# A change to a kernel

A Trainium2 kernel in Tile. Each change is traced through the code before it is run; then its result is given, and at the end why.

## The inputs

From the reference program:

~~~python
D_MODEL = 1024
BATCH = 1
SEQ = 512
DEPTH = 2
CHUNK = 64
N_EVEN = (DEPTH + 1) // 2
N_ODD = DEPTH // 2
D_FF = 2816
DEEPNORM_ALPHA = (2 * DEPTH) ** 0.25
DEEPNORM_BETA = (8 * DEPTH) ** -0.25
LN_EPS = 1e-5
NEG_INF = -1e30
ATT_HEAD_DIM = 64
ATT_WIDTH = 3 * D_MODEL // 4
ATT_HEADS = ATT_WIDTH // ATT_HEAD_DIM
N_PREV_CHUNKS = 8
N_BAND = N_PREV_CHUNKS + 1
REL_CLIP = 128
SSM_WIDTH = D_MODEL - ATT_WIDTH
SSM_GROUP = 16
SSM_GROUPS = SSM_WIDTH // SSM_GROUP
SSM_STATE = 64
DT_MIN = 1e-3
DT_MAX = 1e-1
POOL_WINDOWS = (2, 4, 8, 16)
POOL_WIDTH = D_MODEL // 2
POOL_GROUP = POOL_WIDTH // len(POOL_WINDOWS)
SGU_WIDTH = D_MODEL - POOL_WIDTH
SGU_CHUNK = 128
SGU_HEADS = 4
SGU_HEAD_DIM = SGU_WIDTH // SGU_HEADS
AB_IN = 3 * ATT_WIDTH + SSM_WIDTH
CD_IN = POOL_WIDTH + 2 * SGU_WIDTH
kernel_name = 'hybrid_chunk_causal_encoder'
_first_inputs = setup_inputs
_narrow_inputs = setup_inputs
~~~

The reference program's inputs, by name, type and shape:

~~~text
x: float32 [1, 512, 1024]
ln_g: float32 [2, 3, 1024]
ln_b: float32 [2, 3, 1024]
ffn_w_gate: float32 [2, 2, 1024, 2816]
ffn_w_up: float32 [2, 2, 1024, 2816]
ffn_w_down: float32 [2, 2, 2816, 1024]
ab_w_in: float32 [1, 1024, 2560]
ab_w_out: float32 [1, 1024, 1024]
att_rel_bias: float32 [1, 12, 257]
ssm_a_re: float32 [1, 16, 64]
ssm_a_im: float32 [1, 16, 64]
ssm_log_dt: float32 [1, 16]
ssm_b_re: float32 [1, 16, 64, 16]
ssm_b_im: float32 [1, 16, 64, 16]
ssm_c_re: float32 [1, 16, 16, 64]
ssm_c_im: float32 [1, 16, 16, 64]
ssm_d: float32 [1, 256]
ssm_w_glu: float32 [1, 256, 256]
ssm_b_glu: float32 [1, 256]
cd_w_in: float32 [1, 1024, 1536]
cd_w_out: float32 [1, 1024, 1024]
pool_w: float32 [1, 4, 128, 128]
pool_scale: float32 [1, 512]
sgu_ln_g: float32 [1, 512]
sgu_ln_b: float32 [1, 512]
sgu_w_s: float32 [1, 4, 128, 128]
sgu_b_s: float32 [1, 4, 128]
~~~

## The kernel

This version passes the check below. Parts that the changes do not touch are left out, as marked.

~~~python
import math
from contextlib import contextmanager
from functools import partial
import concourse.bass as bass
import concourse.tile as tile
from concourse import mybir
from concourse.masks import make_identity
from concourse._compat import with_exitstack
F32 = mybir.dt.float32
F32R = mybir.dt.float32r
I32 = mybir.dt.int32
AF = mybir.ActivationFunctionType
ALU = mybir.AluOpType
P = 128
SEQ = 512
D = 1024
NT = SEQ // P
NK = D // P
# ... lines 19 to 23 left out
G = 16
GH = 16
SCH = 8
NC = SEQ // SCH
ALPHA = float(4 ** 0.25)
EPS = 1e-5
RAW = 4
# ... lines 31 to 44 left out
class Trunk:
    def __init__(self, ctx, tc):
# ... lines 47 to 59 left out
        self.ps = ctx.enter_context(tc.tile_pool(name="psum", bufs=8, space=bass.MemoryType.PSUM))
        self.pending, self.mid = [], []
        self.got, self.coming = [], []
        self.dram = ctx.enter_context(tc.tile_pool(name="dram", bufs=1, space=bass.MemoryType.DRAM))
    @contextmanager
    def as_written(self, *engines, after=()):
# ... lines 66 to 68 left out
        start = next(k for k in reversed(range(len(ins))) if ins[k] is last) + 1
# ... lines 70 to 76 left out
    def split(self, src, hi, lo, scale=1.0):
        nc = self.nc
        nc.scalar.activation(out=hi, in_=src, func=AF.Copy, scale=scale)
        if isinstance(scale, float) and scale == 1.0:
            nc.vector.tensor_tensor(out=lo, in0=src, in1=hi.bitcast(F32), op=ALU.subtract)
        else:
            nc.vector.scalar_tensor_tensor(out=lo, in0=src, scalar=scale, in1=hi.bitcast(F32),
                                           op0=ALU.mult, op1=ALU.subtract)
    def load(self, ap, shape):
        if self.got:
            return self.got.pop(0)
        return self.halves(self.fetch(ap, shape), shape)
    def fetch(self, ap, shape):
        raw = self.w.tile([P] + shape, F32, tag="raw", name="raw", bufs=RAW)
        self.nc.sync.dma_start(raw, ap)
        return raw
    def hi_lo(self, shape):
        return [self.w.tile([P] + shape, F32R, tag=n, name=n) for n in ("whi", "wlo")]
    def halves(self, raw, shape):
        hi, lo = self.hi_lo(shape)
        self.split(raw, hi, lo)
        return hi, lo
    def load_next(self):
        if self.coming:
            self.got, got = [], self.got
            got.append(self.load(*self.coming.pop(0)))
            self.got = got
    def mm3(self, ps, ah, al, bh, bl, start, stop, onto=False):
        mm = partial(self.nc.tensor.matmul, skip_group_check=onto)
        mm(ps, ah, bh, start=start, stop=False)
        mm(ps, ah, bl, start=False, stop=False)
        mm(ps, al, bh, start=False, stop=stop)
    def to_xt(self, t, src, hs=(0, 1)):
        for h in hs:
# ... lines 111 to 113 left out
                self.nc.tensor.transpose(p[:, j * P:(j + 1) * P], src[:, k * P:(k + 1) * P], self.ident)
            pv = p.rearrange("p (j c) -> p j c", j=4)
            self.split(pv, self.xh[:, 4 * h:4 * h + 4, t * P:(t + 1) * P],
                       self.xl[:, 4 * h:4 * h + 4, t * P:(t + 1) * P])
    def rstd(self, var, scale, eps):
        nc = self.nc
        v = self.sm.tile([P, 2], F32, name="rs")
# ... lines 121 to 131 stand in the diff
            self.add_to(z[:, h * 512:(h + 1) * 512], p, yscale, s[:, h:h + 1])
        self.ln_rest(t, z, s, (p0, p1), g, b, out, spill, keep)
    def add_to(self, zz, p, scale, total=None):
        self.nc.vector.scalar_tensor_tensor(out=zz, in0=p, scalar=scale, in1=zz, op0=ALU.mult, op1=ALU.add,
                                            **({} if total is None else {"accum_out": total}))
    def ln_rest(self, t, z, s, junk, g, b, out=None, spill=None, keep=False):
        nc = self.nc
        nmu = s[:, 2:3]
        nc.vector.scalar_tensor_tensor(out=nmu, in0=s[:, 0:1], scalar=s[:, 1:2], in1=self.cst[:, 1:2],
                                       op0=ALU.add, op1=ALU.mult)
# ... lines 142 to 148 stand in the diff
        if out is not None:
            for h in range(2):
                c = slice(h * 512, h * 512 + 512)
                nc.vector.scalar_tensor_tensor(out=n[:, c], in0=n[:, c], scalar=rs, in1=b[:, c], op0=ALU.mult, op1=ALU.add)
                nc.sync.dma_start(out[:, c], n[:, c])
            return
        nc.vector.scalar_tensor_tensor(out=n, in0=n, scalar=rs, in1=b, op0=ALU.mult, op1=ALU.add)
        def finish():
            self.to_xt(t, n)
            to = n if spill is not None and not keep else z
            nc.scalar.activation(out=to, in_=n, func=AF.Copy, scale=ALPHA)
            if spill is not None:
                nc.sync.dma_start(spill[t], to)
# ... lines 162 to 165 left out
    def cols(self, bks, stat, a=0, b=SEQ):
        for k in range(NK):
            if k == NK // 2 and self.mid:
                self.mid.pop()()
            for bk, f in bks:
                hi, lo = stat(k, f)
                self.mm3(bk[:, a:b], hi, lo, self.xh[:, k, a:b], self.xl[:, k, a:b], k == 0, k == NK - 1)
    def load_x(self, x, xt):
        w, sync = self.coming, self.nc.sync.dma_start
        def ask(t, h):
            c = slice(512 * h, 512 * h + 512)
            sync(xt[t][:, c], x[t * P:(t + 1) * P, c])
        raw = []
        for h in range(2):
            raw.append(self.fetch(*w[h]))
            ask(0, h)
            ask(1, h)
        bk = self.bank()
        for i in range(WARM):
            self.nc.tensor.transpose(bk[:, 0:P], self.ident, self.ident)
        order = mybir.EngineType.Activation, mybir.EngineType.DVE
        self.got = [self.hi_lo(w[i][1]) for i in range(4)]
        with self.as_written(*order):
            self.split(raw[0], *self.got[0])
            for t in range(2):
                self.to_xt(t, xt[t], (0,))
        ins = self.nc.cur_bb.bb.instructions
        last = [next(i for i in reversed(ins) if i.engine == e) for e in order]
        half = next(i for i in reversed(ins) if i.engine == mybir.EngineType.PE)
        n = len(ins)
        raw.append(self.fetch(*w[2]))
        sync(xt[2], x[2 * P:3 * P])
        raw.append(self.fetch(*w[3]))
        sync(xt[3], x[3 * P:4 * P])
# ... lines 200 to 202 left out
        got = list(self.got)
        def rest():
            with self.as_written(*order, after=last):
                self.split(raw[1], *got[1])
                for t in range(2):
                    self.to_xt(t, xt[t], (1,))
                for i in (2, 3):
                    self.split(raw[i], *got[i])
        self.mid = [rest]
        for t in range(2, NT):
            self.pending.append(lambda t=t: self.to_xt(t, xt[t]))
    def gated(self, fg, wg, wu, keep=1):
        bk, jobs = {}, []
        for m, W in enumerate((wg, wu)):
            Wv = W.rearrange("(k p) f -> p k f", p=P)
            for f in range(2):
                bk[m, f] = self.bank()
            wt = [self.load(Wv[:, kh * 4:kh * 4 + 4, fg * 256:fg * 256 + 256], [4, 256]) for kh in range(2)]
            jobs.append(([(bk[m, f], f) for f in range(2)],
                         lambda k, f, wt=wt: [w[:, k % 4, f * P:f * P + P] for w in wt[k // 4]]))
            if not self.pending:
                self.cols(*jobs.pop())
        if jobs:
            self.cols(*jobs[0], 0, 256)
            self.flush(keep)
            self.mid = [self.flush] if self.pending else []
            self.cols(*jobs[1], 0, 256)
            for m in range(2):
                self.cols(*jobs[m], 256, SEQ)
        return bk
    def plain(self, bk, at, tiles):
        for f in range(2):
# ... lines 235 to 254 stand in the diff
        tq = [pool.tile([P, 2, 4, 256], F32R, tag=f"t{i}", name=f"t{i}") for i in range(4)]
        def whole(out, i, j):
            q = [x[:, 4 * i:4 * i + 4, 256 * j:256 * j + 256].bitcast(F32) for x in (self.xh, self.xl)]
            tt(out=out, in0=q[0], in1=q[1], op=ALU.add)
        def minus(out, a, b):
            tt(out=out, in0=a, in1=b, op=ALU.subtract)
        def keep(i, src):
            self.split(src, tq[i][:, 0], tq[i][:, 1])
# ... lines 263 to 277 left out
    def gated7(self, fg, wg, wu, tq, at, hb, tile):
        tt, act = self.nc.vector.tensor_tensor, self.nc.scalar.activation
        shape = [4, 256]
        X, Y, V, Z = (self.bank() for _ in range(4))
        a11, a12, a21, a22 = (self.fetch(W.rearrange("(k p) f -> p k f", p=P)[:, 4 * kh:4 * kh + 4, fg * 256:fg * 256 + 256],
                                         shape) for W in (wg, wu) for kh in range(2))
        def xq(i, j):
            return [x[:, 4 * i:4 * i + 4, 256 * j:256 * j + 256] for x in (self.xh, self.xl)]
        def part(bk, w, b, start=True):
            for r in range(2):
                for k in range(4):
                    c = slice((1 - r) * P, (2 - r) * P)
                    self.mm3(bk[:, r * 256:r * 256 + 256], w[0][:, k, c], w[1][:, k, c], b[0][:, k], b[1][:, k],
                             start and r == k == 0, k == 3, True)
        w1 = self.halves(a11, shape)
        w2 = self.halves(a12, shape)
        s1 = tile("b11", shape)
        tt(out=s1, in0=a21, in1=a22, op=ALU.add)
        w5 = self.halves(s1, shape)
        part(X, w1, xq(0, 0))
        g = [at.tile([P, SEQ], F32, name="th") for _ in range(2)]
        act(out=g[0], in_=X, func=AF.Copy)
        tt(out=a21, in0=a11, in1=a21, op=ALU.subtract)
        tt(out=a11, in0=s1, in1=a11, op=ALU.subtract)
        w6 = self.halves(a11, shape)
        part(Y, w2, xq(1, 0))
        tt(out=a12, in0=a12, in1=a11, op=ALU.subtract)
        w3 = self.halves(a12, shape)
        part(V, w5, [tq[0][:, i] for i in range(2)])
        tt(out=g[0], in0=g[0], in1=Y, op=ALU.add)
        act(out=g[0], in_=g[0], func=AF.Silu)
        flat = hb.rearrange("p q c -> p (q c)")
        act(out=flat[:, 768:1280], in_=V, func=AF.Copy)
        w4 = self.halves(a22, shape)
        part(X, w6, [tq[1][:, i] for i in range(2)], False)
        act(out=g[1], in_=X, func=AF.Copy)
        w7 = self.halves(a21, shape)
        part(V, w3, xq(1, 1), False)
        tt(out=g[1], in0=g[1], in1=V, op=ALU.add)
        act(out=g[1], in_=g[1], func=AF.Silu)
        part(Z, w4, [tq[3][:, i] for i in range(2)])
        act(out=flat[:, 0:512], in_=Z, func=AF.Copy)
        part(X, w7, [tq[2][:, i] for i in range(2)], False)
        def two(x):
            return x.rearrange("p (r c) -> p r c", r=2)
        tt(out=hb[:, 0:2], in0=two(X), in1=hb[:, 0:2], op=ALU.subtract)
        tt(out=hb[:, 2::5], in0=two(X), in1=hb[:, 3:5], op=ALU.add)
        for h, u in enumerate((hb[:, 0:2], hb[:, 2::5])):
            tt(out=u, in0=u, in1=two(g[h]), op=ALU.mult)
    def seven(self, js, slots, xt, wd, tile):
        nc = self.nc
        tt = nc.vector.tensor_tensor
        wv = wd.rearrange("(j two p) d -> two p j d", two=2, p=P)
        b11, b12, b21, b22 = (wv[i][:, :, c:c + 512] for i in range(2) for c in (0, 512))
        units = [js[i:i + 2] for i in range(0, len(js), 2)]
        Y, Z, X, V = ([self.bank() for _ in range(2)] for _ in range(4))
        def part(b, banks, u, w, start, stop, onto=False):
            hi, lo = w
# ... lines 336 to 342 stand in the diff
                self.add_to(xt[2 * half + t][:, col * 512:col * 512 + 512], banks[t], scale)
        held = []
        for u in units:
            shape, rows = [len(u), 512], slice(u[0], u[-1] + 1)
            at_end = u is units[0], u is units[-1]
            w11, w12 = (tile(n, shape) for n in ("b11", "b12"))
            w21 = self.fetch(b21[:, rows], shape)
            p2 = self.halves(w21, shape)
            nc.sync.dma_start(w11, b11[:, rows])
            p1 = self.halves(w11, shape)
            nc.sync.dma_start(w12, b12[:, rows])
            w22 = self.fetch(b22[:, rows], shape)
            t1 = self.w.tile([P] + shape, F32, tag="raw", name="raw", bufs=RAW)
            tt(out=t1, in0=w11, in1=w12, op=ALU.add)
            tt(out=w12, in0=w12, in1=w22, op=ALU.add)
            tt(out=w11, in0=w11, in1=w12, op=ALU.add)
            tt(out=w21, in0=w21, in1=w11, op=ALU.add)
            q4 = self.halves(w21, shape)
            q5 = self.halves(t1, shape)
            part(0, Y, u, p2, *at_end)
            part(2, Z, u, q4, *at_end)
            part(1, X, u, p1, *at_end)
            part(3, V, u, q5, *at_end)
            held.append((u, shape, rows, w11, w12))
        take(Y, 0, 0, 0.5)
        take(Z, 1, 0, 0.5)
        take(X, 0, 0, 0.5)
        take(V, 1, 1, 0.5)
        for u, shape, rows, w11, w12 in held:
            part(4, X, u, self.halves(w11, shape), False, u is units[-1], True)
        take(X, 0, 1, -0.5)
        for u, shape, rows, w11, w12 in held:
            part(6, V, u, self.load(b22[:, rows], shape), False, u is units[-1], True)
        take(V, 0, 1, 0.5)
        for u, shape, rows, w11, w12 in held:
            part(5, X, u, self.halves(w12, shape), False, u is units[-1], True)
        take(X, 1, 1, -0.5)
        take(X, 1, 0, 0.5)
    def usual(self, Fs, act, wd, res, each, keep=None):
# ... lines 382 to 388 stand in the diff
            for t in range(NT):
                part(F, t, hi, lo)
        kept = [(keep or self.load)(wd[F * P:F * P + P], [D]) for F in Fs[-res:]]
        each = each()
        next(each)
        for t in range(NT):
            for h in range(2):
                for r in range(res):
                    part(Fs[-res + r], t, *kept[r], hs=(h,))
                self.flush(1)
            each.send((t, bk[t]))
    def ffn1(self, wg, wu, wd, g_ap, b_ap, spill, fetch, side, cut=5, n7=3, res=4):
        nc, tc = self.nc, self.tc
        n0 = NF // 2 - n7
# ... lines 403 to 409 stand in the diff
                with tc.tile_pool(name="act0", bufs=1, reuse_waits="tile") as a0:
                    act = {f: tiles(a0, f) for f in range(2 * cut)}
                    act.update(last)
                    steps = iter(())
                    for fg in range(n0):
                        if fg == 1:
                            steps = side([a0.tile([P, 2048], F32R if i == LATE - 1 else F32, name=f"side{i}")
                                          for i in range(LATE)])
                        if fg:
                            for _ in zip(range(S5STEPS[fg - 1]), steps):
                                pass
                        self.plain(self.gated(fg, wg, wu, 0), at, [act[2 * fg], act[2 * fg + 1]])
                    for _ in steps:
                        pass
                    xt = fetch()
                    def add():
                        t, p = yield
                        while True:
                            for h in range(2):
                                self.add_to(xt[t][:, h * 512:h * 512 + 512], p[h], 0.5)
                            t, p = yield
                    self.usual(range(2 * cut), act, wd, res, add)
# ... lines 432 to 446 stand in the diff
                        self.load_next()
# ... lines 448 to 491 stand in the diff
                        xt = fetch()
                    if fg + 1 in first:
                        self.seven(list(range(first[first.index(fg + 1) - 1], fg + 1)), slots, xt, wd, held)
            n = [0]
            def keep(rows, shape):
                n[0] += 1
                if n[0] % 2 == 0:
                    return self.load(rows, shape)
                w = [held(i, shape, F32R) for i in ("b11", "b12")]
                self.split(self.fetch(rows, shape), *w)
                return w
            def norm():
                g, b = self.ln_params(g_ap, b_ap, ap, "t0")
                t, p = yield
                while True:
                    if t < NT - 1:
                        self.load_next()
# ... lines 509 to 515 stand in the diff
        ba = []
        def part(bk, t, c, h, hi, lo, i):
            sh, sl = stat[c]
            self.mm3(bk, sh[:, t * P:t * P + P], sl[:, t * P:t * P + P], hi, lo, i == 0, i == 7)
        def fetch(grp, h):
            raw = Wv[:, grp[0]:grp[1] + 1, h * 512:h * 512 + 512]
            return self.load(raw, [2, 512])
        nxt = fetch(groups[0], 0)
        yield
        for gi, grp in enumerate(groups):
            hi, lo = nxt
            if gi == 0:
                ba += [self.bank() for _ in range(NT)]
            for i, c in enumerate(grp):
                for t in range(NT):
                    part(ba[t], t, c, 0, hi[:, i], lo[:, i], gi * 2 + i)
                    if i == 1 and t == 0 and gi < 3:
# ... lines 533 to 539 stand in the diff
                hi, lo = kept[gi]
                for i, c in enumerate(grp):
                    part(bb, t, c, 1, hi[:, i], lo[:, i], gi * 2 + i)
                if gi == 1:
                    self.flush(1)
            if t >= NT - 2:
                self.load_next()
            self.ln_tile(t, get_z(t), ba[t], bb, 1.0, g, b, None, spill)
# ... lines 548 to 554 left out
    def vexp(self, x, xc, kf, p):
# ... lines 556 to 559 left out
        ts(out=kf, in0=kf, scalar1=MAGIC, scalar2=None, op0=ALU.subtract)
        stt(out=xc, in0=kf, scalar=-LN2_HI, in1=xc, op0=ALU.mult, op1=ALU.add)
        stt(out=xc, in0=kf, scalar=-LN2_LO, in1=xc, op0=ALU.mult, op1=ALU.add)
        ts(out=p, in0=xc, scalar1=1.0 / math.factorial(8), scalar2=None, op0=ALU.mult)
        for i in range(7, 0, -1):
            stt(out=p, in0=p, scalar=1.0 / math.factorial(i), in1=xc, op0=ALU.add, op1=ALU.mult)
# ... lines 566 to 569 left out
    def s5_prepare(self, pk_ap, slots):
# ... lines 571 to 574 left out
        self.s5d = {n: self.dram.tile([P, G * P], F32, name="s5" + n) for n in ("bh", "bl", "ch", "cl", "th", "tl")}
        self.s5r = [self.dram.tile([P, G * NC], F32, name=f"s5r{i}") for i in range(2)]
        self.us_d = self.dram.tile([SEQ, G * GH], F32, name="us_d")
        tt, ts, stt = nc.vector.tensor_tensor, nc.vector.tensor_scalar, nc.vector.scalar_tensor_tensor
        free = [[t, 0] for t in slots[:-1]]
        def take(*shape):
            n = math.prod(shape)
# ... lines 582 to 591 left out
        are, aim, ldt = (pk[:, i * G:(i + 1) * G] for i in range(3))
# ... lines 593 to 610 left out
        tt(out=m, in0=dt, in1=are, op=ALU.mult)
# ... lines 612 to 614 left out
        tt(out=r, in0=dt, in1=aim, op=ALU.mult)
# ... lines 616 to 621 left out
        tt(out=x2, in0=r, in1=r, op=ALU.mult)
# ... lines 623 to 642 left out
        tt(out=PR[:, :, 1:2], in0=mg.unsqueeze(2), in1=cn.unsqueeze(2), op=ALU.mult)
        tt(out=PI[:, :, 1:2], in0=mg.unsqueeze(2), in1=sn.unsqueeze(2), op=ALU.mult)
# ... lines 645 to 667 left out
        tt(out=den, in0=are, in1=are, op=ALU.mult)
        tt(out=t1, in0=aim, in1=aim, op=ALU.mult)
        tt(out=den, in0=den, in1=t1, op=ALU.add)
        nc.vector.reciprocal(out=den, in_=den)
        tt(out=cr, in0=nr, in1=are, op=ALU.mult)
        tt(out=t1, in0=ni, in1=aim, op=ALU.mult)
        tt(out=cr, in0=cr, in1=t1, op=ALU.add)
        tt(out=cr, in0=cr, in1=den, op=ALU.mult)
        tt(out=ci, in0=ni, in1=are, op=ALU.mult)
        tt(out=t1, in0=nr, in1=aim, op=ALU.mult)
        tt(out=ci, in0=ci, in1=t1, op=ALU.subtract)
        tt(out=ci, in0=ci, in1=den, op=ALU.mult)
        crb = cr.unsqueeze(2).to_broadcast([P, G, GH])
        cib = ci.unsqueeze(2).to_broadcast([P, G, GH])
        V = take(G, GH)
        W = take(G, GH)
        X = take(G, GH)
        z = take(G, GH)
        ts(out=X, in0=bsw, scalar1=sgn, scalar2=None, op0=ALU.mult)
        tt(out=V, in0=bst, in1=crb, op=ALU.mult)
        tt(out=z, in0=X, in1=cib, op=ALU.mult)
        tt(out=V, in0=V, in1=z, op=ALU.subtract)
        tt(out=W, in0=X, in1=crb, op=ALU.mult)
        tt(out=z, in0=bst, in1=cib, op=ALU.mult)
# ... lines 692 to 700 left out
        tt(out=t1, in0=mg, in1=mg, op=ALU.mult)
        tt(out=t2, in0=t1, in1=t1, op=ALU.mult)
        tt(out=self.mag8, in0=t2, in1=t2, op=ALU.mult)
        for _ in range(3):
# ... lines 705 to 758 left out
    def mix_ab(self, W, Wout, rel, wglu, g_ap, b_ap, xspill, spill):
        nc, tc = self.nc, self.tc
        Wv = W.rearrange("(k p) f -> p k f", p=P)
        tt, ts, stt = nc.vector.tensor_tensor, nc.vector.tensor_scalar, nc.vector.scalar_tensor_tensor
        with tc.tile_pool(name="m1", bufs=1, reuse_waits="tile") as m1, \
                tc.tile_pool(name="m2", bufs=2, reuse_waits="tile") as m2:
# ... lines 765 to 779 left out
            def values(r, tiles):
# ... lines 781 to 783 left out
                for t in tiles:
                    bk = self.bank()
                    for k in range(NK):
                        hi, lo = weights[f"v{r}"][k // 4]
# ... lines 788 to 796 left out
            def qk(p, out):
                for nm, sc in (("q", -0.125), ("k", 1.0)):
                    hi, lo = weights[nm + str(p)][0]
# ... lines 800 to 819 left out
            def scores(p, q_h, q_l, k_h, k_l, pr):
                pr += [m2.tile([P, 1280], F32, tag="pr", name="pr") for _ in range(2)]
                sums = [self.sm.tile([P, 4], F32, name="sums") for _ in range(2)]
                mx = [self.sm.tile([P, 4], F32, name="mx") for _ in range(2)]
                for tiles in ((0, 1), (2,), (3,)):
                    banks = [self.bank() for _ in range(2)]
# ... lines 826 to 845 left out
                    for h in range(2):
                        sm = sums[h][:, tiles[0]:tiles[-1] + 1]
                        nc.vector.reciprocal(out=sm, in_=sm)
                        for i in tiles:
                            pi = pr[h][:, off[i]:off[i] + (i + 1) * P]
                            nc.scalar.activation(out=pi, in_=pi, func=AF.Copy, scale=sums[h][:, i:i + 1])
# ... lines 852 to 856 left out
                for _ in range(NSLOTS - 11):
                    yield
            yf = [None]
            def weigh(n, pr):
                p, h = n // 2, n % 2
                if h == 0:
                    yf[0] = m1.tile([P, SEQ], F32, tag="yf", name="yf")
                tmp = m1.tile([P, SEQ], F32, tag="ytmp", name="ytmp")
# ... lines 865 to 871 left out
                for parts in (((0, 0, 512),), ((1, 0, 384),), ((2, 0, 256), (3, 256, 128))):
# ... lines 873 to 876 left out
                    for j, o, w in parts:
                        for i in range(j, NT):
                            nc.tensor.transpose(bk[:, n:n + P], pr[:, off[i] + j * P:off[i] + (j + 1) * P], self.ident)
                            n += P
                    ph = m2.tile([P, SEQ], F32R, tag="ph", name="ph")
                    pl = m2.tile([P, SEQ], F32R, tag="pl", name="pl")
                    self.split(bk[:, :n], ph[:, :n], pl[:, :n])
# ... lines 884 to 888 left out
                mine, other = slice(64 * h, 64 * h + 64), slice(64 - 64 * h, 128 - 64 * h)
                nc.scalar.activation(out=tmp[mine], in_=pv[other], func=AF.Copy)
                tt(out=yf[0][mine], in0=pv[mine], in1=tmp[mine], op=ALU.add)
                if h == 1:
                    y = m1.tile([P, 2, SEQ], F32R, tag="vy", name=f"y{p}", bufs=6)
                    self.split(yf[0], y[:, 0], y[:, 1])
                    stat[p] = (y[:, 0], y[:, 1])
                yield
            def s5_in(tiles):
                hl = weights["us"]
                for t in tiles:
                    bk = self.bank()
                    for k in range(NK):
                        hi, lo = hl[k // 4]
                        self.mm3(bk[:, 0:256], self.xh[:, k, t * P:t * P + P], self.xl[:, k, t * P:t * P + P],
                                 hi[:, k % 4], lo[:, k % 4], k == 0, k == NK - 1)
                    ut = m1.tile([P, 256], F32, tag="tg", name="ut", bufs=2)
# ... lines 906 to 912 stand in the diff
                                      self.us_d.rearrange("(c t) d -> c t d", t=SCH)[:, :, j * P:(j + 1) * P])
                nc.scalar.activation(out=z, in_=zt.rearrange("c t (g h) -> c g t h", h=GH), func=AF.Copy)
                yield
                yield
                uv, lv = (x.rearrange("p (j g) c -> p g j c", j=2) for x in (uh, ul))
                for q in range(2):
# ... lines 919 to 922 left out
                    qs = slice(4 * q, 4 * q + 4)
                    self.split(bk.rearrange("p (g j c) -> p g j c", j=2, c=NC), uv[:, qs], lv[:, qs])
                    yield
            def s5_s():
                sh = m1.tile([P, G, NC], F32R, tag="ssh", name="ssh")
                sl = m1.tile([P, G, NC], F32R, tag="ssl", name="ssl")
                for x in (sh, sl):
                    nc.gpsimd.memset(x.bitcast(F32)[:, :, 0:1], 0.0)
                return sh, sl
            def mats(name, gc, tags=None):
                out = []
                for i, x in enumerate("hl"):
                    if tags:
                        t = m1.tile([P, 4, P], F32R, tag=tags[i], name="st" + x)
                    else:
                        t = m2.tile([P, 4, P], F32R, tag="st" + x, name="st" + x)
# ... lines 939 to 942 left out
            def s5_state(j, uh, ul, sh, sl):
                gs = slice(8 * j, 8 * j + 8)
                rc = m1.tile([P, 512], F32, tag="rc", name="rc")
                rs = m1.tile([P, 512], F32, tag="rs", name="rs")
# ... lines 947 to 950 left out
                for q in range(2):
                    bh, bl = m[q]
                    for i in range(4):
                        g = 4 * q + i
                        self.mm3(bk[:, g * NC:(g + 1) * NC], bh[:, i], bl[:, i], uh[:, 8 * j + g], ul[:, 8 * j + g],
# ... lines 956 to 958 left out
                a, b, c = (m1.tile([P, 512], F32, tag="t" + x, name="t" + x) for x in "abc")
                yield
                top, bot = slice(0, 64), slice(64, 128)
# ... lines 962 to 969 left out
                yield from rotate(bk, a, b, ALU.subtract)
# ... lines 971 to 1003 left out
            def s5_turn(z, gth, banks):
                for q in range(2):
# ... lines 1006 to 1009 left out
                    banks.append(src)
                    views = [x.rearrange("p j (c t) -> p t j c", t=SCH)[:, 4 * q:4 * q + 4] for x in gth]
                    self.split(src, *views)
                    yield
            def s5_glu(gh, gl, banks):
                hi, lo = weights["glu"]
                yh = m1.tile([P, 2, SEQ], F32R, tag="ssh", name="ybh")
                yl = m1.tile([P, 2, SEQ], F32R, tag="ssl", name="ybl")
                for j in range(2):
                    bk = self.bank()
                    for k in range(2):
                        self.mm3(bk, hi[:, k, j * P:(j + 1) * P], lo[:, k, j * P:(j + 1) * P], gh[:, k], gl[:, k],
# ... lines 1022 to 1024 left out
                    th = m1.tile([P, 512], F32, tag="tg", name="th5", bufs=2)
                    nc.scalar.activation(out=th, in_=bk, func=AF.Tanh, scale=0.25, bias=self.bg[:, j:j + 1])
                    tv = th.rearrange("p (c t) -> p t c", t=SCH)
                    for q in range(2):
                        tq = tv[:, 4 * q:4 * q + 4]
                        stt(out=tq, in0=tq, scalar=1.0, in1=banks[q][:, :, j], op0=ALU.add, op1=ALU.mult)
                    self.split(th, yh[:, j], yl[:, j], 0.25)
                    stat[6 + j] = (yh[:, j], yl[:, j])
                    yield
            stat = [None] * 8
            def every(g):
                for _ in g:
# ... lines 1037 to 1050 left out
            u = [m1.tile([P, G, NC], F32R, tag=t, name=t) for t in ("uh", "ul")]
# ... lines 1052 to 1056 left out
            for i, _ in enumerate(qk(0, cur)):
                if i == 13:
                    next(su)
            every(su)
            every(values(0, (3,)))
            ask_qk(0, 1)
            def get_z(t):
# ... lines 1064 to 1070 stand in the diff
                    ss.extend(s5_s())
                    yield from s5_state(0, *u, *ss)
                    yield from values(1, (0, 1))
                if p == 1:
                    yield from s5_state(1, *u, *ss)
                    yield from values(1, (2, 3))
                    ask_out(0, 0)
                if p == 2:
                    ys.append(m1.tile([P, SCH, P], F32, tag="sz", name="sz"))
# ... lines 1080 to 1084 left out
                if p == 4:
                    yield from values(2, (2, 3))
                    gth.extend(m1.tile([P, 2, SEQ], F32R, tag=t, name="g" + t) for t in ("uh", "ul"))
                    yield from s5_turn(ys[0], gth, banks)
                    glu.append(s5_glu(*gth, banks))
                    for _ in range(2):
                        next(glu[0])
                        yield
                    next(proj)
                    yield
                if p == 5:
                    yield from glu[0]
                    for _ in zip(range(28), proj):
# ... lines 1098 to 1104 left out
            def ask_glu():
                weights["glu"] = self.load(wglu.rearrange("(k p) f -> p k f", p=P), [2, 256])
            ahead[4, 5] = (ask_glu,)
            def pair(p, cur):
                pr = []
                yield from scores(p, *cur, pr)
                a, b = (weigh(2 * p + h, pr[h]) for h in range(2))
                for _ in range(3):
                    next(a)
                    yield
                for _ in range(2):
# ... lines 1116 to 1118 left out
                for _ in b:
                    yield
            with self.as_written(mybir.EngineType.PE):
                for p in range(NPAIR):
# ... lines 1123 to 1126 left out
                    for _ in pair(p, cur):
# ... lines 1128 to 1141 left out
    def mix_cd(self, W, Wout, pool_w, pool_s, ln2, wsT, b_s, xt, g_ap, b_ap):
        nc, tc = self.nc, self.tc
        Wv = W.rearrange("(k p) f -> p k f", p=P)
        tt, ts, stt = nc.vector.tensor_tensor, nc.vector.tensor_scalar, nc.vector.scalar_tensor_tensor
        PAD = 16
        with tc.tile_pool(name="n1", bufs=1, reuse_waits="tile") as n1, \
                tc.tile_pool(name="n2", bufs=2, reuse_waits="tile") as n2:
            wv = [self.load(Wv[:, kq * 2:kq * 2 + 2, 1024:1536], [2, 512]) for kq in range(4)]
            bks = [self.bank() for _ in range(NT)]
            for t in range(NT):
                if t >= 2:
                    self.flush(NT - 1 - t)
                for k in range(NK):
                    hi, lo = wv[k // 2]
# ... lines 1156 to 1195 left out
            stat = []
            def cols(c0):
                hi, lo = self.load(Wv[:, :, c0:c0 + P], [NK, P])
# ... lines 1199 to 1203 left out
            def pool_in(g, bk):
                w = 2 << g
                a = pad[0]
                nc.scalar.activation(out=a[:, PAD:], in_=bk, func=AF.Copy)
                cur = a
                for i in range(g + 1):
                    d = 1 << i
                    nx = pad[1 + i % 2]
                    tt(out=nx[:, PAD:], in0=cur[:, PAD:], in1=cur[:, PAD - d:PAD + SEQ - d], op=ALU.add)
                    cur = nx
                m = n2.tile([P, SEQ], F32, tag="pm", name="pm")
                stt(out=m[:, w - 1:], in0=cur[:, PAD + w - 1:], scalar=1.0 / w, in1=a[:, PAD + w - 1:],
                    op0=ALU.mult, op1=ALU.subtract)
                tt(out=m[:, 0:w - 1], in0=cur[:, PAD:PAD + w - 1], in1=inv[:, 0:w - 1], op=ALU.mult)
                tt(out=m[:, 0:w - 1], in0=m[:, 0:w - 1], in1=a[:, PAD:PAD + w - 1], op=ALU.subtract)
                mh = n2.tile([P, SEQ], F32R, tag="mh", name="mh")
                ml = n2.tile([P, SEQ], F32R, tag="ml", name="ml")
                self.split(m, mh, ml)
                pooled[g] = (mh, ml)
            def result(i, src, scale):
                yh = n1.tile([P, SEQ], F32R, name=f"yh{i}")
                yl = n1.tile([P, SEQ], F32R, name=f"yl{i}")
                self.split(src, yh, yl, scale)
                stat.append((yh, yl))
            def pool_out(g):
                bk = self.bank()
                self.mm3(bk, pwh[:, g], pwl[:, g], *pooled[g], True, True)
                result(g, bk, psc[:, g:g + 1])
            def gate_in(h, bk):
                u = n2.tile([P, SEQ], F32, tag="v", name="u")
                tmp = n2.tile([P, SEQ], F32, tag="vt", name="vt")
                self.gelu2(bk, u, tmp)
                ug[h] = u
            def gate_out(h):
                sv = self.bank()
                for n in range(NT):
                    self.mm3(sv[:, n * P:(n + 1) * P], vh[n][:, h * P:(h + 1) * P], vl[n][:, h * P:(h + 1) * P],
# ... lines 1241 to 1254 left out
            pool_out(2)
            gate_in(1, cols(5 * P))
            pool_out(3)
            gate_out(0)
            gate_in(2, cols(6 * P))
            gate_out(1)
# ... lines 1261 to 1267 stand in the diff
                      cd_in, cd_out, pool_w, pool_s, sgu_ln, wsT, b_s, out):
    k = Trunk(ctx, tc)
    s0 = [k.dram.tile([P, D], F32, name=f"s0_{t}") for t in range(NT)]
    s1 = [k.dram.tile([P, D], F32, name=f"s1_{t}") for t in range(NT)]
    def first(*Ws):
        k.coming = []
        for W, c0, n in Ws:
            Wv, w = W.rearrange("(k p) f -> p k f", p=P), 1024 // n
            k.coming += [(Wv[:, i * w:i * w + w, c0:c0 + n], [w, n]) for i in range(8 // w)]
    with tc.tile_pool(name="xa", bufs=1, reuse_waits="tile") as xa:
        def x_tiles():
            pairs = [xa.tile([P, 2, D], F32, tag=f"x{i}", name=f"x{i}") for i in range(2)]
            return [pairs[t // 2][:, t % 2] for t in range(NT)]
        def x_again():
            xt = x_tiles()
            for t in range(NT):
                tc.nc.sync.dma_start(xt[t], x[t * P:(t + 1) * P])
                tc.nc.scalar.activation(out=xt[t], in_=xt[t], func=AF.Copy, scale=ALPHA)
            return xt
        def side(slots):
            return k.s5_prepare(s5pk, [xa.tile([P, 2048], F32, tag=f"x{i}", name=f"xs{i}") for i in range(2)] + slots)
        first((wg[0, 0], 0, 256), (wu[0, 0], 0, 256))
        k.load_x(x, x_tiles())
        first((ab_in, 2 * AW, 256))
        k.ffn1(wg[0, 0], wu[0, 0], wd[0, 0], ln_g[0, 0], ln_b[0, 0], s0, x_again, side)
    first((wg[0, 1], 0, 256))
    k.mix_ab(ab_in, ab_out, rel, w_glu, ln_g[0, 1], ln_b[0, 1], s0, s1)
    with tc.tile_pool(name="xb", bufs=1, reuse_waits="tile") as xb:
        xt = [xb.tile([P, D], F32, name=f"xb{t}") for t in range(NT)]
        def x_back():
            for t in range(NT):
                tc.nc.sync.dma_start(xt[t], s1[t])
            return xt
        first((wg[1, 0], 0, 256), (wu[1, 0], 0, 256))
        k.ffn7(xt, wg[0, 1], wu[0, 1], wd[0, 1], ln_g[0, 2], ln_b[0, 2], fetch=x_back)
        first((cd_in, 1024, 512))
        k.ffn7(xt, wg[1, 0], wu[1, 0], wd[1, 0], ln_g[1, 0], ln_b[1, 0])
        first((wg[1, 1], 0, 256))
        k.mix_cd(cd_in, cd_out, pool_w, pool_s, sgu_ln, wsT, b_s, xt, ln_g[1, 1], ln_b[1, 1])
        k.ffn7(xt, wg[1, 1], wu[1, 1], wd[1, 1], ln_g[1, 2], ln_b[1, 2], out=out)
def _layout(i):
    import numpy as np
    idx = np.clip(128 + np.arange(P)[:, None] - np.arange(256)[None, :], -128, 128) + 128
    are, aim = (np.tile(i[n][0].T, (2, 1)) for n in ("ssm_a_re", "ssm_a_im"))
# ... lines 1312 to 1314 left out
    dcol = np.tile(i["ssm_d"][0].reshape(G, GH).T, (SCH, 1))
# ... lines 1316 to 1318 left out
    return {
        "x": i["x"][0], "ln_g": i["ln_g"], "ln_b": i["ln_b"],
        "wg": i["ffn_w_gate"], "wu": i["ffn_w_up"], "wd": i["ffn_w_down"],
# ... lines 1322 to 1346 left out
~~~

## The check

Each version is built for the chip and then run in the instruction-level simulator with its race detector on. The run must end, and the outputs must be finite and agree with the reference within bounds. A version can fail by a data race, a semaphore race, a deadlock, NaN or inf, wrong values, a read of memory that it has not written, or a refusal by the build. The simulator fills memory that was never written with NaN and refuses most reads of bytes that still belong to an earlier tile. Tile gives a tile its slot at its first write; tiles of one tag take their slots in the order in which the code first writes them, while other ready work may be reordered; a deadlock over slots is found when the kernel is built.

## Change 1, to the kernel above

~~~diff
--- before.py
+++ after.py
@@ -121,11 +121,15 @@
         nc.gpsimd.tensor_scalar(out=v[:, 0:1], in0=var, scalar1=scale, scalar2=eps, op0=ALU.mult, op1=ALU.add)
         nc.gpsimd.tensor_tensor(out=v[:, 1:2], in0=v[:, 0:1], in1=self.cst[:, 0:1], op=ALU.pow)
         return v[:, 1:2]
-    def ln_params(self, g_ap, b_ap, pool, tag=None):
-        gb = pool.tile([P, 2, D], F32, **({"tag": tag} if tag else {}), name="lngb")
-        for i, ap in enumerate((g_ap, b_ap)):
-            self.nc.sync.dma_start(gb[:, i], ap.partition_broadcast(P))
-        return gb[:, 0], gb[:, 1]
+    def ln_params(self, g_ap, b_ap, pool=None, tag=None):
+        if pool:
+            gb = pool.tile([P, 2, D], F32, tag=tag, name="lngb")
+            g, b = gb[:, 0], gb[:, 1]
+        else:
+            g, b = (self.w.tile([P, D], F32, tag="raw", name=n, bufs=RAW) for n in ("lng", "lnb"))
+        self.nc.sync.dma_start(g, g_ap.partition_broadcast(P))
+        self.nc.sync.dma_start(b, b_ap.partition_broadcast(P))
+        return g, b
     def ln_tile(self, t, z, p0, p1, yscale, g, b, out=None, spill=None, keep=False):
         s = self.sm.tile([P, 6], F32, name="st")
         for h, p in enumerate((p0, p1)):
@@ -142,7 +146,7 @@
         for h, p in enumerate(junk):
             nc.scalar.activation(out=p, in_=z[:, h * 512:(h + 1) * 512], func=AF.Square, bias=nmu,
                                  accum_out=s[:, 3 + h:4 + h])
-        n = self.w.tile([P, D], F32, tag="raw", name="n", bufs=RAW)
+        n = self.w.tile([P, D], F32, tag="zf", name="zf", bufs=2)
         nc.vector.scalar_tensor_tensor(out=n, in0=z, scalar=nmu, in1=g, op0=ALU.add, op1=ALU.mult)
         nc.gpsimd.tensor_tensor(out=s[:, 5:6], in0=s[:, 3:4], in1=s[:, 4:5], op=ALU.add)
         rs = self.rstd(s[:, 5:6], 1.0 / D, EPS)
@@ -235,20 +239,23 @@
             th = at.tile([P, SEQ], F32, name="th")
             self.nc.scalar.activation(out=th, in_=bk[0, f], func=AF.Silu)
             self.nc.vector.tensor_tensor(out=th, in0=th, in1=bk[1, f], op=ALU.mult)
-            self.split(th, *tiles[f])
+            self.split(th.rearrange("p (a c) -> p a c", a=2), *tiles[f])
     def quarters(self, bk, at, hb):
         for f in range(2):
             th = at.tile([P, SEQ], F32, name="th")
             self.nc.scalar.activation(out=th, in_=bk[0, f], func=AF.Silu)
             self.nc.vector.tensor_tensor(out=hb[:, 0:3:2] if f else hb[:, 1::6], in0=th.rearrange("p (a c) -> p a c", a=2),
                                          in1=bk[1, f].rearrange("p (a c) -> p a c", a=2), op=ALU.mult)
-    def blocks(self, hb, sl):
-        tt = self.nc.vector.tensor_tensor
+    def blocks(self, sl):
+        tt, hb = self.nc.vector.tensor_tensor, self.whole_tile(sl)
         tt(out=hb[:, 3], in0=hb[:, 7], in1=hb[:, 2], op=ALU.subtract)
         tt(out=hb[:, 5], in0=hb[:, 1], in1=hb[:, 7], op=ALU.subtract)
         tt(out=hb[:, 4], in0=hb[:, 3], in1=hb[:, 1], op=ALU.subtract)
         tt(out=hb[:, 6], in0=hb[:, 0], in1=hb[:, 4], op=ALU.add)
-        self.split(hb[:, 0:7], sl[:, 0], sl[:, 1])
+        self.split(hb[:, 0:7], sl[:, 0:7], sl[:, 7:14])
+    @staticmethod
+    def whole_tile(sl):
+        return sl[:, 7:15].bitcast(F32)
     def token_sums(self, pool, scratch):
         tt = self.nc.vector.tensor_tensor
         A, B, C = (scratch[:, i * 1024:(i + 1) * 1024].rearrange("p (k c) -> p k c", k=4) for i in range(3))
@@ -336,7 +343,7 @@
             for i, j in enumerate(u):
                 for t in range(2):
                     c = slice(t * P, t * P + P)
-                    self.mm3(banks[t], slots[j][:, 0, b, c], slots[j][:, 1, b, c], hi[:, i], lo[:, i],
+                    self.mm3(banks[t], slots[j][:, b, c], slots[j][:, 7 + b, c], hi[:, i], lo[:, i],
                              start and i == 0, stop and i == len(u) - 1, onto)
         def take(banks, half, col, scale):
             for t in range(2):
@@ -382,7 +389,8 @@
         bk = [[self.bank() for _ in range(2)] for _ in range(NT)]
         def part(F, t, hi, lo, hs=(0, 1)):
             for h in hs:
-                self.mm3(bk[t][h], act[F][0][:, t * P:t * P + P], act[F][1][:, t * P:t * P + P],
+                c = slice(t % 2 * P, t % 2 * P + P)
+                self.mm3(bk[t][h], act[F][0][:, t // 2, c], act[F][1][:, t // 2, c],
                          hi[:, h * 512:h * 512 + 512], lo[:, h * 512:h * 512 + 512], F == Fs[0], F == Fs[-1])
         for F in Fs[:-res]:
             hi, lo = self.load(wd[F * P:F * P + P], [D])
@@ -403,7 +411,7 @@
         with tc.tile_pool(name="act", bufs=1, reuse_waits="tile") as ap, \
                 tc.tile_pool(name="at", bufs=2, reuse_waits="tile") as at:
             def tiles(pool, f):
-                a = pool.tile([P, 2, SEQ], F32R, name=f"act{f}")
+                a = pool.tile([P, 2, 2, SEQ // 2], F32R, name=f"act{f}")
                 return a[:, 0], a[:, 1]
             last = {f: tiles(ap, f) for f in range(2 * cut, 2 * n0)}
             with self.as_written(mybir.EngineType.PE):
@@ -432,15 +440,14 @@
                 with tc.tile_pool(name="act7", bufs=1, reuse_waits="tile") as a7:
                     slots = {}
                     for fg in range(n0, n0 + n7):
-                        slots[fg] = a7.tile([P, 2, 7, 256], F32R, name=f"sl{fg}")
-                        hb = a7.tile([P, 8, 256], F32, tag="hb", name="hb")
-                        self.quarters(self.gated(fg, wg, wu), at, hb)
-                        self.blocks(hb, slots[fg])
+                        slots[fg] = a7.tile([P, 15, 256], F32R, name=f"sl{fg}")
+                        self.quarters(self.gated(fg, wg, wu), at, self.whole_tile(slots[fg]))
+                        self.blocks(slots[fg])
                     self.seven(list(range(n0, n0 + n7)), slots, xt, wd,
                                lambda n, shape: a7.tile([P] + shape, F32, tag=f"{n}_{shape[0]}", name=n))
             Fs = range(2 * cut, 2 * n0)
             def norm():
-                g, b = self.ln_params(g_ap, b_ap, ap)
+                g, b = self.ln_params(g_ap, b_ap)
                 t, p = yield
                 while True:
                     if t >= NT - 2:
@@ -448,44 +455,40 @@
                     self.ln_tile(t, xt[t], *p, 0.5, g, b, None, spill, True)
                     t, p = yield
             self.usual(Fs, last, wd, res, norm)
-    def ffn7(self, xt, wg, wu, wd, g_ap, b_ap, out=None, fetch=None, groups=(3, 3, 3), res=4, sevens=(3, 5, 6, 8, 9)):
+    def ffn7(self, xt, wg, wu, wd, g_ap, b_ap, out=None, fetch=None, groups=(3, 3, 3), res=4, sevens=(2, 3, 5, 6, 8, 9, 10)):
         first = [sum(groups[:i]) for i in range(len(groups) + 1)]
         n7 = first[-1]
         with self.tc.tile_pool(name="act", bufs=1, reuse_waits="tile") as ap, \
                 self.tc.tile_pool(name="at", bufs=2, reuse_waits="tile") as at:
             slots, act = {}, {}
             def held(n, shape, dt=F32):
-                return ap.tile([P] + shape, dt, tag=n, name=n, bufs=2)
+                return ap.tile([P] + shape, dt, tag=f"{n}_{math.prod(shape)}", name=n)
             def slot():
-                return ap.tile([P, 2, 7, 256], F32R, tag="sl", name="sl", bufs=max(groups))
+                return ap.tile([P, 15, 256], F32R, tag="sl", name="sl", bufs=max(groups))
             with self.as_written(mybir.EngineType.PE):
-                scratch = slot().bitcast(F32).rearrange("p a b c -> p (a b c)")
+                scratch = slot().bitcast(F32).rearrange("p a c -> p (a c)")
                 sums = self.token_sums(ap, scratch)
                 tq = next(sums)
                 for fg in range(NF // 2):
-                    by7, hb = fg in sevens, None
-                    if by7 or fg < n7:
-                        hb = at.tile([P, 8, 256], F32, tag="hb", name="hb", bufs=1)
-                    if by7:
+                    sl = slot()
+                    hb = self.whole_tile(sl)
+                    if fg in sevens:
                         self.gated7(fg, wg, wu, tq, at, hb, held)
                     else:
                         bk = self.gated(fg, wg, wu)
                         if fg < n7:
                             self.quarters(bk, at, hb)
-                    sl = slot()
                     if fg < n7:
                         slots[fg] = sl
-                        self.blocks(hb, sl)
+                        self.blocks(sl)
+                    elif fg in sevens:
+                        for f, c in enumerate((slice(1, None, 6), slice(0, 3, 2))):
+                            act[2 * fg + f] = [sl[:, 2 * f:2 * f + 2], sl[:, 7:15][:, c]]
+                            self.split(hb[:, c], *act[2 * fg + f])
                     else:
-                        flat = sl.rearrange("p a b c -> p (a b c)")
                         for f in range(2):
-                            act[2 * fg + f] = [flat[:, i * 1024 + (1 - f) * 512:i * 1024 + (1 - f) * 512 + 512] for i in range(2)]
-                        if by7:
-                            v = flat[:, 0:2048].rearrange("p (i r h c) -> p i r h c", i=2, r=2, h=2)
-                            for h, q in enumerate((hb[:, 0:2], hb[:, 2::5])):
-                                self.split(q, v[:, 0, :, h], v[:, 1, :, h])
-                        else:
-                            self.plain(bk, at, [act[2 * fg], act[2 * fg + 1]])
+                            act[2 * fg + f] = [sl[:, 4 * f + 2 * i:4 * f + 2 * i + 2] for i in range(2)]
+                        self.plain(bk, at, [act[2 * fg], act[2 * fg + 1]])
                     if fg < 2:
                         next(sums)
                     if fg == 0 and fetch is not None:
@@ -509,7 +512,7 @@
                     self.ln_tile(t, xt[t], *p, 0.5, g, b, None if out is None else out[t * P:(t + 1) * P])
                     t, p = yield
             self.usual(range(2 * n7, NF), act, wd, res, norm, keep)
-    def out_proj(self, W, stat, order, get_z, g_ap, b_ap, pool, spill=None):
+    def out_proj(self, W, stat, order, get_z, g_ap, b_ap, spill=None):
         Wv = W.rearrange("(c p) d -> p c d", p=P)
         groups = [order[i:i + 2] for i in range(0, 8, 2)]
         res = {}
@@ -533,7 +536,7 @@
                         nxt = fetch(groups[gi + 1], 0)
                     yield
         kept = [fetch(grp, 1) for grp in groups]
-        g, b = self.ln_params(g_ap, b_ap, pool)
+        g, b = self.ln_params(g_ap, b_ap)
         for t in range(NT):
             bb = self.bank()
             for gi, grp in enumerate(groups):
@@ -906,7 +909,7 @@
                     nc.scalar.activation(out=ut, in_=bk[:, 0:256], func=AF.Copy)
                     nc.sync.dma_start(self.us_d[t * P:(t + 1) * P], ut)
             def s5_u(uh, ul):
-                zt = m2.tile([P, SCH, P], F32, tag="pr", name="zt")
+                zt = self.w.tile([P, SCH, P], F32, tag="zf", name="zt", bufs=2)
                 z = m1.tile([P, 8, SCH, GH], F32, tag="sz", name="sz")
                 for j in range(2):
                     nc.sync.dma_start(zt[j * NC:(j + 1) * NC],
@@ -1064,7 +1067,7 @@
                 z = m2.tile([P, D], F32, tag="pr", name="z")
                 nc.sync.dma_start(z, xspill[t])
                 return z
-            proj = self.out_proj(Wout, stat, [0, 1, 2, 3, 6, 7, 4, 5], get_z, g_ap, b_ap, m1, spill)
+            proj = self.out_proj(Wout, stat, [0, 1, 2, 3, 6, 7, 4, 5], get_z, g_ap, b_ap, spill)
             ss, ys, gth, banks, glu = [], [], [], [], []
             def others(p):
                 if p == 0:
@@ -1261,7 +1264,7 @@
             gate_in(3, cols(7 * P))
             gate_out(2)
             gate_out(3)
-            for _ in self.out_proj(Wout, stat, list(range(8)), lambda t: xt[t], g_ap, b_ap, n1):
+            for _ in self.out_proj(Wout, stat, list(range(8)), lambda t: xt[t], g_ap, b_ap):
                 pass
 @with_exitstack
 def kernel_body(ctx, tc, x, ln_g, ln_b, wg, wu, wd, ab_in, ab_out, rel, s5pk, w_glu,
~~~

### Trace

1. The diff, in order.
   - `ln_params`: with a pool, tag as given; without one, two `[P, D]` tiles of tag `raw` (4 slots).
   - `ln_rest`: `n` moves from `raw` to a new tag `zf`, 2 slots.
   - `plain`: splits `th` viewed as `[P, 2, 256]`.
   - `blocks`, `whole_tile`: the F32 work area becomes blocks 7 to 14 of a 15-block slot; hi goes to 0:7, lo to 7:14.
   - `seven.part`: reads `slots[j][:, b, c]` and `[:, 7 + b, c]`.
   - `usual.part`: activations indexed `[:, t // 2, c]`.
   - `ffn1`: `act` tiles become `[P, 2, 2, 256]`; `hb` goes; `ln_params` takes no pool.
   - `ffn7`: `sevens` gains 2 and 10; `held` gets a tag with the element count and loses `bufs=2`; `slot()` is called before the gates; `hb` goes; the `act` layout changes.
   - `out_proj`: drops its pool. `zt` moves from `pr` to `zf`.

2. Lo written over its own source. In `blocks`, `self.split(hb[:, 0:7], sl[:, 0:7], sl[:, 7:14])` first copies hb to hi, then computes `lo = src - hi` with the output on exactly the bytes of `src`. Does a write run ahead of a read? Output and in0 have the same start, steps and count, so each element is written where it was read. The Trainium skill says `tensor_tensor` reaches 2×_1P at most, not the split-halves mode whose partial overlaps go wrong. The last read of block 7 is in `hb[:, 5]`, before the split. Closed.

3. Block numbers for `seven`. `quarters` fills blocks 1, 7 (f=0) and 0, 2 (f=1). `blocks` then fills 3, 5, 4, 6. For b = 0, hi is block 0 and lo is block 7, which is where hb[0]'s lo went. For b = 6 these are 6 and 13. Closed by the bounds 0:7 and 7:14.

4. Layout for fg 9 and 10 through `gated7`. The old code sent `hb[:, 0:2]` to token half 0 and `hb[:, 2::5]` (blocks 2, 7) to half 1, with row r = 1 - f. So f=0 is blocks 1 and 7; f=1 is blocks 0 and 2. The new slices `slice(1, None, 6)` over eight blocks give 1, 7, and `slice(0, 3, 2)` gives 0, 2. Hi goes to blocks 0:2 and 2:4 of the slot, clear of 7:15. For t=3, `usual` reads `[:, 1, 128:256]`, the last 128 tokens. The order agrees. The `plain` branch would use blocks 0 to 7 and is likewise consistent.

5. Slot rotation in `ffn7`: three `sl` slots. fg 0 takes the first, scratch the second, fg 1 the third. fg 2 needs scratch's slot, and its first write is now inside `gated7`. Both `next(sums)` calls have been made by the end of fg 1, so the scratch users stand earlier in program order, and `tq` is as filled as it was when fg 3 was the first seven. fg 3 waits for fg 0's slot, whose readers are the matmuls of `seven([0, 1, 2])`, earlier on the PE. No cycle arises here.

6. `zf` with two slots. `usual` calls `self.flush(1)` before `each.send`, and `out_proj` calls it at `gi == 1`, so one older finish can hold an `n` while the new one takes the second slot. `zt` relies on flushes in left-out lines; that stays unsettled. `lng` and `lnb` hold two `raw` slots; the two `load_next` calls in those loops find the other two.

7. Space in `ffn7`, per partition: `hb` −8192; three slots +3072; `zf` +8192; the b11/b12 tags go from 2 x 2 x 4096 = 16384 to 2 x (4096 + 2048) = 12288, −4096. Net −1024 bytes, so no growth there.

8. `held` with one slot. Its pool is `tc.tile_pool(name="act", bufs=1, ...)`, and the explicit `bufs=2` is gone. Users in `seven` for three js: units of 2 and 1 give shapes `[2, 512]` and `[1, 512]`, tags `b11_1024` and `b11_512` (b12 alike). Both units stay in the `held` list together, but in separate tags. Fine. In `gated7`, `tile("b11", [4, 256])` is also `b11_1024`; s1 is last read by `tt(out=a11, in0=s1, ...)` and released before the next user. Fine.

9. The third user is `keep`, which the diff does not touch: `w = [held(i, shape, F32R) for i in ("b11", "b12")]`, with `usual` passing shape `[D]`, so the count is 1024 and the tags are `b11_1024` and `b12_1024`. `kept = [(keep or self.load)(...) for F in Fs[-res:]]`, res = 4, Fs = range(18, 22). Call 1: n = 1, `held`. Call 2: n = 2, `load`. Call 3: n = 3, `held` again. Call 4: `load`. Calls 1 and 3 both ask for `b11_1024` and `b12_1024`, and both results sit in `kept`. Under the old `bufs=2` they had a slot each; now there is one.

10. Can call 3's tile wait until call 1's is free? Readers: `for t in range(NT)`, `for h`, `for r in range(res): part(Fs[-res + r], t, *kept[r], hs=(h,))`. `kept[0]` is read at t = 0, 1, 2, 3, the last time at t=3, h=1. `kept[2]` is first read at t=0, h=0, r=2, before that. The split that writes `kept[2]` needs `kept[0]` released, hence the t=3 matmuls on `kept[0]`. The t=0 matmul on `kept[2]` needs that split. It also accumulates into `bk[0][0]` before the F=21 matmul, whose result `each.send` hands to the norm. Could the PE run all of `kept[0]`'s matmuls first? The call to `usual` is indented outside `as_written(mybir.EngineType.PE)`, so that wrapper does not pin it. The later t matmuls of r=0 would have to be hoisted past the waiting ones.

11. Does such hoisting rescue it? The banks `bk` are eight, all taken at the start, so a reorder would not lack PSUM. But the slot request of `kept[2]` is made in program order ahead of the matmuls that release `kept[0]`, and the passing code gave the pair two slots precisely where both stay live. In written order the dependency is a cycle: split(kept[2]) → release(kept[0]) → matmul at t=3 → preceding matmul at t=0 on kept[2] → split(kept[2]). Nothing printed lets the accumulation at t=0 finish without `kept[2]`.

12. Weighing. Layout, aliasing and space come out consistent. The one-slot `held` under two simultaneously kept weight pairs is the fault, and it occurs in every `ffn7` call. A slot deadlock is found while building, ahead of any numerical effect. The forecast is a deadlock at build over tags `b11_1024` and `b12_1024`; the remaining doubt is whether the scheduler hoists all of `kept[0]`'s matmuls.

Verdict before the run: it deadlocks (chance of passing: 8 in 100).

### Result

The version deadlocked.

~~~text
DeadlockException: Deadlock detected!
Tile b11_8764 (needed by I-8768, InstActivation from kernel.py::79) is waiting for a slot of tag 'b11_1024' of pool 'act' (bufs=1); all of that tag's slots are held by b11_8752.
Tile whi_8995 (needed by I-8997, InstActivation from kernel.py::79) is waiting for a slot of tag 'whi' (without tag= or offset=, a tile's tag is its name) of pool 'w' (bufs=5); all of that tag's slots are held by whi_8760, whi_8772, whi_8805, whi_8848, whi_8906.
Tile raw_9305 (needed by I-9306, InstDMACopy from kernel.py::91) is waiting for a slot of tag 'raw' (without tag= or offset=, a tile's tag is its name) of pool 'w' (bufs=4); all of that tag's slots are held by raw_8766, raw_8993, raw_9243, raw_9249.
If the tiles on a line above must be live at the same time, raise bufs= for their tag or give some of them another tag.
  line 1346, in kernel: with _tile.TileContext(nc) as tc:
~~~

## Trying a fix

Steps 9 to 11 found this fault: b11_8764 is the third `keep` call's `b11_1024` tile and b11_8752 is the first's, held in `kept` at bufs=1. The third pair needs room of its own; the `sl` slot that fg 8 gives up after the last `seven` stays unused.

~~~diff
--- before.py
+++ after.py
@@ -501,5 +501,9 @@
                 if n[0] % 2 == 0:
                     return self.load(rows, shape)
-                w = [held(i, shape, F32R) for i in ("b11", "b12")]
+                if n[0] == 1:
+                    w = [held(i, shape, F32R) for i in ("b11", "b12")]
+                else:
+                    flat = slot().rearrange("p a c -> p (a c)")
+                    w = [flat[:, i * D:i * D + D] for i in range(2)]
                 self.split(self.fetch(rows, shape), *w)
                 return w
~~~

Call 1 keeps the single `b11_1024` and `b12_1024` slots, and call 3 takes an `sl` tile. Only fg 9 and fg 10 still hold two of the three, so it waits only for fg 8's readers, which are earlier. The pair needs 2048 of 3840 elements, and no space is added. The remaining risk is a fault or space shortfall in later phases that the deadlock hid; the trace's count of minus 1024 bytes makes that less likely. Chance of passing: 83 in 100.

The patched version was refused by the build.

~~~text
DOES NOT COMPILE: [INTERNAL_ERROR] [NCC_INLA001] Unhandled exception with message: === BIR verification failed ===
Reason: Instruction output is consumed by FP32r matmult I-2641 but is not rounded to FP32r
Instruction: I-2320
Opcode: TensorTensor
Instruction Source: (TensorTensor: I-2320)Source Kernel "kernel:"File "kernel.py",line 247
Output index: 0
Argument AP:
Access Pattern: [[3840,128],[1536,2],[1,256]]
Offset: 2048
Memory Location: {sl8_2193}@SB<0,161280>(128x15360)#Internal DebugInfo: <sl8_2193||[128, 15, 256]>
[cut]
~~~

### A second try, on top of the first

The deadlock is gone; it hid this refusal, which the first try did not touch. I-2320, counted from sl8_2193, is `quarters`' first `tensor_tensor` of fg 8, f=0: offset 2048 and step 1536 are blocks 8 and 14. I-2641 is `seven`'s first matmul and reads block 0. The bytes differ, and the later lo split does not help: the refusal pairs any F32 writer of a tile with its FP32r matmuls. `whole_tile` in the change makes those writers, in `ffn1` and in `ffn7`. The work area must be its own tile, at both places. The slot returns to 14 blocks. In `ffn7`, `hb` 8192, slots 43008, `zf` 8192 and held tags 12288 would exceed the passing kernel by 4096, so the two 2048-byte held tiles share `th`.

~~~diff
--- before.py
+++ after.py
@@ -247,6 +247,6 @@
             self.nc.vector.tensor_tensor(out=hb[:, 0:3:2] if f else hb[:, 1::6], in0=th.rearrange("p (a c) -> p a c", a=2),
                                          in1=bk[1, f].rearrange("p (a c) -> p a c", a=2), op=ALU.mult)
-    def blocks(self, sl):
-        tt, hb = self.nc.vector.tensor_tensor, self.whole_tile(sl)
+    def blocks(self, hb, sl):
+        tt = self.nc.vector.tensor_tensor
         tt(out=hb[:, 3], in0=hb[:, 7], in1=hb[:, 2], op=ALU.subtract)
         tt(out=hb[:, 5], in0=hb[:, 1], in1=hb[:, 7], op=ALU.subtract)
@@ -254,7 +254,4 @@
         tt(out=hb[:, 6], in0=hb[:, 0], in1=hb[:, 4], op=ALU.add)
         self.split(hb[:, 0:7], sl[:, 0:7], sl[:, 7:14])
-    @staticmethod
-    def whole_tile(sl):
-        return sl[:, 7:15].bitcast(F32)
     def token_sums(self, pool, scratch):
         tt = self.nc.vector.tensor_tensor
@@ -441,7 +438,8 @@
                     slots = {}
                     for fg in range(n0, n0 + n7):
-                        slots[fg] = a7.tile([P, 15, 256], F32R, name=f"sl{fg}")
-                        self.quarters(self.gated(fg, wg, wu), at, self.whole_tile(slots[fg]))
-                        self.blocks(slots[fg])
+                        slots[fg] = a7.tile([P, 14, 256], F32R, name=f"sl{fg}")
+                        hb = a7.tile([P, 8, 256], F32, tag="hb", name="hb")
+                        self.quarters(self.gated(fg, wg, wu), at, hb)
+                        self.blocks(hb, slots[fg])
                     self.seven(list(range(n0, n0 + n7)), slots, xt, wd,
                                lambda n, shape: a7.tile([P] + shape, F32, tag=f"{n}_{shape[0]}", name=n))
@@ -463,7 +461,9 @@
             slots, act = {}, {}
             def held(n, shape, dt=F32):
+                if math.prod(shape) == SEQ:
+                    return at.tile([P] + shape, dt, tag="th", name=n)
                 return ap.tile([P] + shape, dt, tag=f"{n}_{math.prod(shape)}", name=n)
             def slot():
-                return ap.tile([P, 15, 256], F32R, tag="sl", name="sl", bufs=max(groups))
+                return ap.tile([P, 14, 256], F32R, tag="sl", name="sl", bufs=max(groups))
             with self.as_written(mybir.EngineType.PE):
                 scratch = slot().bitcast(F32).rearrange("p a c -> p (a c)")
@@ -472,5 +472,5 @@
                 for fg in range(NF // 2):
                     sl = slot()
-                    hb = self.whole_tile(sl)
+                    hb = at.tile([P, 8, 256], F32, tag="hb", name="hb", bufs=1)
                     if fg in sevens:
                         self.gated7(fg, wg, wu, tq, at, hb, held)
@@ -481,8 +481,8 @@
                     if fg < n7:
                         slots[fg] = sl
-                        self.blocks(sl)
+                        self.blocks(hb, sl)
                     elif fg in sevens:
                         for f, c in enumerate((slice(1, None, 6), slice(0, 3, 2))):
-                            act[2 * fg + f] = [sl[:, 2 * f:2 * f + 2], sl[:, 7:15][:, c]]
+                            act[2 * fg + f] = [sl[:, 4 * f + 2 * i:4 * f + 2 * i + 2] for i in range(2)]
                             self.split(hb[:, c], *act[2 * fg + f])
                     else:
~~~

Every `sl` tile that a matmul reads is now written only by the F32R splits. Against the passing kernel, `ffn7` nets zero bytes: plus 8192 for `zf`, minus 8192 from the held tags. `ffn1` trades `lngb` for `zf`. The shared `th` tag has two slots, free before each `seven` and again before the next gates. What remains at risk is slot order in `th` and a later fault, such as `zf` under pending finishes. Chance of passing: 80 in 100.

The patched version passed the check.

The run confirms that two kept pairs in separate room and work tiles apart from `sl` pass together; the patched version was not run on a chip. It cures both faults for the check, and gives up the in-place work area and its 15-block slot. "any F32 writer of a tile" is wider than the runs show: `s5_s` passes with `nc.gpsimd.memset(x.bitcast(F32)[:, :, 0:1], 0.0)` on an F32R tile, though the uses of that tile stand in left-out lines. No run tested the `th` sharing alone.

## Why change 1 failed

Two tiles that must live together need two slots of their tag, or different tags; the message itself says so. In the passing kernel `bufs=2` in `held` gave the two pairs that `keep` fills a slot each, and the change dropped it while `keep` stood unedited. The `whi` and `raw` lines of the message are likely consequences.

The run of the first try uncovered a second fault with a rule of its own: the build refuses an instruction output that it takes to be consumed by an FP32r matmul and that is not rounded to FP32r. In the passing kernel `hb` was an F32 tile of its own, and only `split` wrote the `act` and `blocks` data into the F32R slot. `whole_tile` let `quarters` write F32 values there. The refused output also covers block 14, which the lo split into `sl[:, 7:14]` does not overwrite. The run therefore does not show whether an output that was wholly overwritten would be refused too. Keeping the F32 work values out of the tile avoids the question.

On a chip. The build stops while the instructions are being ordered, so no program exists and nothing reaches a chip.

The trace in hindsight. The forecast of a deadlock was right, and by the right cause; steps 9 and 10 decided it. Step 11 adds a remark that the verdict does not need: that a reorder would not lack PSUM because all eight banks are taken at the start. Tile gives a slot at the first write, and with `Fs[:-res]` empty here that comes at each t, so the remark does not follow. The open doubt of step 12, whether the scheduler would hoist all matmuls on `kept[0]` ahead, is settled: the build did not get past the wait.

Step 12 also names one fault and calls the aliasing consistent. The run of the first try shows a second fault there. Step 2 asked only whether a write runs ahead of a read, and nothing in the trace asked whether F32 values may be written into a tile that FP32r matmuls read. Step 6 left `zt` unsettled because the flushes stand in left-out lines; the patched version passed with `zt` and `n` sharing `zf`.

To carry over. When a change gives a helper's tag a new name or drops its `bufs`, go through every caller of that helper, unchanged ones too, and count how many of its tiles are live at once for each resulting tag. When it moves a work area into an F32R tile, check that the build accepts what each instruction writes there, besides the order of reads and writes.
